# A change to a kernel

A Trainium2 kernel in raw Bass. Each change is traced through the code before it is run; then its result is given, and at the end why.

## The inputs

From the reference program:

~~~python
D_MODEL = 1024
BATCH = 1
SEQ = 256
DEPTH = 2
HEAD_DIM = 64
ROPE_THETA = 10000.0
NORM_EPS = 1e-6
NEG = -1e30
BRANCH_W = D_MODEL // 2
N_BRANCH = 4
NSA_HEADS = BRANCH_W // HEAD_DIM
NSA_KV = 2
NSA_R = NSA_HEADS // NSA_KV
CMP_LEN = 32
CMP_STRIDE = 16
CMP_HIDDEN = 256
SEL_LEN = 64
SEL_TOPK = 16
NSA_WINDOW = 512
SEL_Q_CHUNK = 32
FORCE_BONUS = 1e3
SWA_HEADS = BRANCH_W // HEAD_DIM
SWA_KV = 2
SWA_R = SWA_HEADS // SWA_KV
SWA_WINDOW = 128
Q_BLOCK = 128
CONV_CH = BRANCH_W
CONV_WIDTH = 31
POOL_CH = BRANCH_W
POOL_WINDOWS = (2, 4, 8, 16)
POOL_GROUPS = 4
POOL_GROUP_CH = POOL_CH // POOL_GROUPS
D_FF = ((8 * D_MODEL // 3) + 127) // 128 * 128
FFN_CONV_WIDTH = 3
IN_SIZES = (
    NSA_HEADS * HEAD_DIM,
    3 * 2 * NSA_KV * HEAD_DIM,
    3 * NSA_HEADS,
    SWA_HEADS * HEAD_DIM,
    2 * SWA_KV * HEAD_DIM,
    2 * CONV_CH,
    POOL_CH,
)
IN_COLS = sum(IN_SIZES)
DEPTH_2 = 1
CTX_LEN = 256
GRID_W = 64
SSD_HEADS = 16
SSD_HEAD_DIM = 64
SSD_GROUPS = 2
OFF_Z = 0
def setup_inputs(seed=0):
    out = dict(first_inputs(seed))
    for name, value in second_inputs(seed + 1).items():
        if name != "x":
            out[name + "_2"] = value
    return out
def setup_inputs(seed=0):
    import zlib
    import numpy as np
    out = dict(_drawn_inputs(seed))
    spreads = {}
    factors = {'swa_sinks': 4.641,
     'conv_b': 4.104,
     'conv_ln_b': 8.0,
     'ffn_conv_b': 4.75,
     'ctx_2': 8.0,
     'c_ctx_2': 7.734,
     'b_mod_2': 7.028,
     'conv_b_2': 8.0,
     'a_log_2': 3.998,
     'd_skip_2': 64.0,
     'ssd_norm_g_2': 28.351,
     'q_norm_g_2': 8.0,
     'k_norm_g_2': 8.0,
     'ln1_b_2': 2.768,
     'b_rg_2': 37.259,
     'b_re_2': 64.0,
     'ln2_b_2': 2.76}
    for name, (base, spread) in spreads.items():
        noise = np.random.default_rng([zlib.crc32(name.encode()), seed]).standard_normal(out[name].shape)
        drawn = base * np.exp(spread * noise) if base else spread * noise
        out[name] = jnp.asarray(drawn.astype(out[name].dtype))
    for name, factor in factors.items():
        out[name] = (out[name] * factor).astype(out[name].dtype)
    return out
~~~

## The kernel

This version passes the check below. Parts that the changes do not touch are left out, as marked.

~~~python
from contextlib import ExitStack
import numpy as np
import concourse.bass as bass
import concourse.mybir as mybir
F32 = mybir.dt.float32
ALU = mybir.AluOpType
ACT = mybir.ActivationFunctionType
AX_X = mybir.AxisListType.X
P = 128
T = 256
TT = T // P
D = 1024
KD = D // P
LAYERS = 2
DH = 64
# ... lines 16 to 18 left out
SLOTS = 4
CH = 2048
DFF = 2816
# ... lines 22 to 28 stand in the diff
        out[name] = (at, width)
        at += width
    return out, at
COLS, N_COLS = offsets([
# ... lines 33 to 36 left out
ROWS, N_ROWS = offsets([("mix_post", D), ("ffn_post", D), ("sinks", 8)])
CONST, N_CONST = offsets([
# ... lines 39 to 42 left out
def constants():
    c = np.zeros((P, N_CONST), np.float32)
    def put(name, value):
        at, width = CONST[name]
# ... lines 47 to 73 left out
class Jobs:
    def __init__(self, psum, filled, drained, region=REGION, ring=4):
        self.psum, self.filled, self.drained, self.region, self.ring = psum, filled, drained, region, ring
        self.jobs, self.turn, self.sum, self.next = {}, {}, {}, 0
    def plan(self, name, region=None, drains=1):
        if region is None:
            region, self.next = f"a{self.next % self.ring}", self.next + 1
        before, turn = self.sum.get(region, 0), self.turn.get(region, 0)
        self.jobs[name] = (region, turn + 1, before, before + drains)
        self.turn[region], self.sum[region] = turn + 1, before + drains
    def out(self, name):
        at, width = self.region[self.jobs[name][0]]
        return self.psum[:, at:at + width]
    def claim(self, pe, name):
        region, _, before, _ = self.jobs[name]
        if before:
            pe.wait_ge(self.drained[region], before)
    def fill(self, ins, name):
        ins.then_inc(self.filled[self.jobs[name][0]], 1)
    def wait_filled(self, eng, name):
        region, turn, _, _ = self.jobs[name]
        eng.wait_ge(self.filled[region], turn)
    def drain(self, ins, name):
        ins.then_inc(self.drained[self.jobs[name][0]], 1)
    def wait_drained(self, eng, name):
        region, _, _, after = self.jobs[name]
        eng.wait_ge(self.drained[region], after)
# ... lines 101 to 108 left out
            eng.wait_ge(self.sem, self.n - less)
def bc(ap, shape):
# ... lines 111 to 120 stand in the diff
    jobs.plan("ga")
    for t in range(TT):
# ... lines 123 to 130 left out
    for kv in range(2):
# ... lines 132 to 163 left out
                    jobs.plan(("obT", t), drains=4)
            jobs.plan(("up", n, i))
# ... lines 166 to 174 stand in the diff
        for c in range(2):
            jobs.plan(("down", c, t), f"a{2 * t + c}", drains=2)
BRANCH_ORDER = (2, 0, 3, 1)
def layer_block(nc, l, mem, ring, landed, used, wts, psum, sems, cols_dram, rows_dram, loaded):
    filled = {r: sems(f"filled_{r}") for r in REGION}
    drained = {r: sems(f"drained_{r}") for r in REGION}
    jobs = Jobs(psum, filled, drained)
# ... lines 182 to 223 left out
    small = mem["small"]
    brT, mixT, bglu, cpad, acc, tmp = (mem[k] for k in ("brT", "hT", "bglu", "cpad", "acc", "tmp"))
    cols, rows, const = mem["cols"], mem["rows"], mem["const"]
    def K(name, a=0, b=None):
        at, width = CONST[name]
        return const[:, at + a:at + (width if b is None else b)]
    def C(name, a=0, b=None):
        at, width = COLS[name]
        return cols[:, at + a:at + (width if b is None else b)]
    def R(name):
        at, width = ROWS[name]
        return rows[:, at:at + width]
    ident = K("ident")
# ... lines 237 to 247 left out
    csc = mem["csc"]
    with nc.Block() as block:
        @block.sync
# ... lines 251 to 285 stand in the diff
                    for t in range(TT):
                        if w == "kv":
# ... lines 288 to 295 left out
                        if half == 1 and t == 0:
                            jobs.fill(mm, (w, t))
                    if half == 0:
# ... lines 299 to 305 stand in the diff
                    mm = pe.matmul(jobs.out("ga")[:, 24 * t:24 * t + 24], hT[:, k, t * P:(t + 1) * P],
                                   C("w_ga", 24 * k, 24 * k + 24), start=(k == 0), stop=(k == KD - 1))
# ... lines 308 to 310 left out
            def blocks_fm(name):
                chunk = next_chunk().rearrange("p (k m) -> p k m", k=KD)
                jobs.claim(pe, name)
                for b in range(2):
                    for k in range(KD):
                        mm = pe.matmul(jobs.out(name)[:, b * T:(b + 1) * T], chunk[:, k, b * P:(b + 1) * P], hT[:, k, :],
                                       start=(k == 0), stop=(k == KD - 1))
                        if k == 0:
# ... lines 319 to 327 stand in the diff
            for i in range(2):
                release(blocks_fm(("c", i)))
# ... lines 330 to 336 left out
            for kv in range(2):
                for half in range(2):
                    chunk = next_chunk().rearrange("p (l h) -> p l h", l=8)
# ... lines 340 to 455 left out
            for n in BRANCH_ORDER:
                for half in range(2):
# ... lines 458 to 461 left out
                    chunk = next_chunk().rearrange("p (k n) -> p k n", k=4)
# ... lines 463 to 490 left out
            for c in range(2):
                for half in range(2):
                    chunk = next_chunk().rearrange("p (k n) -> p k n", k=4)
                    for t in range(TT):
                        mm = to_tokens("wo", c, half, t, chunk, mixT)
                    if half == 0:
# ... lines 497 to 506 stand in the diff
            for j in range(FB):
# ... lines 508 to 511 left out
            for i in range(FB // 2):
                chunk = next_chunk().rearrange("p (k n) -> p k n", k=2)
                for k in range(2):
                    pe.wait_ge(f_ready, 2 * i + k + 1)
                    for t in range(TT):
                        for c in range(2):
# ... lines 518 to 522 left out
                            if 2 * i + k == FB - 1:
                                jobs.fill(mm, name)
# ... lines 525 to 533 stand in the diff
            order = Signal(a_order)
            def square(src, out, total, sig):
# ... lines 536 to 547 stand in the diff
            copy_out("ga", small[:, 0:48], jobs.out("ga")[:, 0:48], func=ACT.Sigmoid)
# ... lines 549 to 619 left out
            for t in range(TT):
                jobs.wait_filled(act, ("obT", t))
                for b in range(4):
                    jobs.drain(act.activation(brT[:, 1, b, t * P:(t + 1) * P], jobs.out(("obT", t))[:, b * P:(b + 1) * P], ACT.Silu,
                                              scale=C("ln_g", b, b + 1), bias=C("ln_b", b, b + 1)), ("obT", t))
            def post(kind, c, t):
                name = (kind, c, t)
                jobs.wait_filled(act, name)
                jobs.drain(act.activation(tm[:, t, c * 512:(c + 1) * 512], jobs.out(name), ACT.Copy), name)
                region, _, before, _ = jobs.jobs[name]
                act.wait_ge(drained[region], before + 1)
                jobs.drain(act.activation(jobs.out(name), jobs.out(name), ACT.Square, accum_out=ss4[:, t, c:c + 1]), name)
# ... lines 632 to 637 stand in the diff
            for j in range(FB + 1):
                if j < FB:
# ... lines 640 to 643 left out
                    for b in range(2):
                        n = 2 * j + b
                        act.activation(u[:, b * T:(b + 1) * T], jobs.out(("ffn", j))[:, b * T:(b + 1) * T], ACT.Identity,
                                       scale=C("fw", 3 * n + 2, 3 * n + 3), bias=C("fb", n, n + 1)).then_inc(ffn_init, 1)
                if j >= 1:
                    u = hq[(j - 1) % 2][:, ((j - 1) // 2 % 2) * 512:((j - 1) // 2 % 2) * 512 + 512]
                    jobs.wait_drained(act, ("ffn", j - 1))
                    act.activation(u[:, 0:T], u[:, 0:T], ACT.Gelu_apprx_tanh).then_inc(gelued, 1)
# ... lines 652 to 655 left out
        def _(dve):
            order = Signal(v_order)
            conv = Signal(conv_done)
            def norm_tiles(first):
                for t in range(TT):
                    dve.wait_ge(rstd_ready, first)
                    dve.tensor_scalar(tm[:, t, :], x[:, t, :], rstd[:, t:t + 1], None, ALU.mult).then_inc(normed, 1)
            def scaled_turn(kind, g):
                for c in range(2):
                    for t in range(TT):
                        name = (kind, c, t)
                        jobs.wait_filled(dve, name)
# ... lines 668 to 676 stand in the diff
                tab = [K("rope", 64 * i + 32 * t, 64 * i + 32 * t + 32) for i in range(3)]
# ... lines 678 to 685 left out
                dve.tensor_tensor(dst, dst, rtmp[:, at:at + n * width].rearrange("p (n c) -> p n c", n=n), ALU.add).then_inc(roped, 1)
            for t in range(TT):
                jobs.wait_drained(dve, ("kv", t))
# ... lines 689 to 727 left out
                order.up(dve.tensor_copy(mem["hsum"][:, kv, :, 0:30], h[:, 0, :, 0:30]))
                order.here(dve)
                jobs.drain(dve.tensor_tensor(mem["hsum"][:, kv, :, 0:30], mem["hsum"][:, kv, :, 0:30], h[:, 1, :, 0:30], ALU.add), ("hid", kv))
# ... lines 731 to 745 left out
                        conv.up(dve.tensor_scalar(acc[:, b, :], bglu[:, b, 0:T], w, C("conv_b", b, b + 1), ALU.mult, ALU.add))
# ... lines 747 to 855 left out
            for bi, n in enumerate(BRANCH_ORDER):
                dve.wait_ge(gates_ready, bi + 1)
                for i in range(4):
# ... lines 859 to 868 left out
                    jobs.drain(dve.tensor_tensor(dst, jobs.out(name), g2, ALU.mult), name)
            def residual(kind, g, first):
                for t in range(TT):
                    dve.wait_ge(rstd_ready, first)
# ... lines 873 to 875 left out
                                                      op0=ALU.mult, op1=ALU.mult))
# ... lines 877 to 885 stand in the diff
                for step in (1, 2):
                    for b in range(2):
# ... lines 888 to 893 left out
                        ins = dve.scalar_tensor_tensor(out=u[:, b * T + step:(b + 1) * T], in0=out[:, b * T:(b + 1) * T - step], scalar=w,
                                                       in1=u[:, b * T + step:(b + 1) * T], op0=ALU.mult, op1=ALU.add)
                        if step == 2 and b == 1:
                            jobs.drain(ins, ("ffn", j))
# ... lines 898 to 901 left out
        def _(pool):
# ... lines 903 to 913 left out
            for m in range(4):
                kv = m // 2
                for par in range(2):
                    src = cdT[64 * par:64 * par + 64, m, :].rearrange("p (n r) -> p n r", r=16)
                    for half in range(2):
                        s = src[:, half:half + CMP_N, :].rearrange("p n (l r) -> p l n r", r=2)[:, :, :, par]
                        ps = C("pos", 16 * kv + 8 * half, 16 * kv + 8 * half + 8)[64 * par:64 * par + 64, :]
                        ins = pool.tensor_tensor(flat[64 * par:64 * par + 64, m, 8 * half:8 * half + 8, :], s,
# ... lines 922 to 941 left out
            def post(kind, turn):
# ... lines 943 to 948 left out
                pool.wait_ge(rstd_ready, turn)
# ... lines 950 to 952 left out
            for j in range(FB):
                u = hq[j % 2][:, (j // 2 % 2) * 512:(j // 2 % 2) * 512 + 512]
                pool.wait_ge(gelued, j + 1)
                pool.tensor_tensor(fT[:, j, :], u[:, 0:T], u[:, T:2 * T], ALU.mult).then_inc(f_ready, 1)
# ... lines 957 to 983 stand in the diff
                jobs.plan(("in", s, c, t))
# ... lines 985 to 998 left out
        for half in range(2):
# ... lines 1000 to 1039 left out
def block2(nc, mem, ring, landed, used, wts, psum, sems, cols_dram, rows_dram, ctx_dram, out_dram):
    region = {**{f"a{i}": (i * 512, 512) for i in range(4)}, "s0": (2048, 512), "s1": (2560, 512), "t": (3072, 512), "u": (3584, 512)}
    filled = {r: sems(f"filled2_{r}") for r in region}
    drained = {r: sems(f"drained2_{r}") for r in region}
# ... lines 1044 to 1050 stand in the diff
    xbc_ready = sems("xbc_ready")
    dt_neg, dt_exp, dt_u, dt_ln, dt_ready = (sems(n) for n in ("dt_neg", "dt_exp", "dt_u", "dt_ln", "dt_ready"))
# ... lines 1053 to 1084 left out
    hT, xdt, bcf, z, q, kv, xs, bt, wx, y, kT, qT, p, pt, m, cb = (mem[k] for k in (
        "hT", "xdt", "bcf", "z", "q", "kv", "xs", "bt", "wx", "y", "kT", "qT", "p", "pt", "m", "cb"))
    x, const, cols, rows, sm = mem["x"], mem["const"], mem["cols2"], mem["rows2"], mem["sm"]
# ... lines 1088 to 1094 left out
    ctx_tm = y
    at = [0]
# ... lines 1097 to 1109 stand in the diff
        at2[0] += n
        return sm2[:, at2[0] - n:at2[0]]
# ... lines 1112 to 1126 left out
    aT = mem["aT"]
    combT = mem["combT"]
# ... lines 1129 to 1131 left out
    def C(name, a=0, b=None):
        o, width = COLS2[name]
        return cols[:, o + a:o + (width if b is None else b)]
# ... lines 1135 to 1137 left out
    ident = K("ident")
    first = LAYERS * N_LAYER_CHUNKS
    with nc.Block() as block:
        @block.sync
        def _(sp):
            sp.dma_start(ctx_tm[:, :, :], ctx_dram.rearrange("(t p) d -> p t d", p=P)).then_inc(ctx_in, 16)
# ... lines 1144 to 1150 stand in the diff
                sp.dma_start(out_dram[t * P:(t + 1) * P, :], x[:, t, :]).then_inc(stored, 16)
# ... lines 1152 to 1170 stand in the diff
                for i, b in enumerate(blocks):
                    mm = pe.transpose(out[0:b.shape[1], i * step:i * step + P], b, ident)
# ... lines 1173 to 1190 stand in the diff
                    pe.wait_ge(ctx_in, 16)
                for c in range(2):
# ... lines 1193 to 1201 left out
            def tokens(kind, tiles, names):
                for half in range(2):
                    chunk = next_chunk().rearrange("p (k n) -> p k n", k=4)
                    for tile, name in zip(tiles, names):
                        if half == 0:
                            jobs.claim(pe, name)
                        for k in range(4):
                            mm = pe.matmul(jobs.out(name), hT[:, 4 * half + k, tile * P:(tile + 1) * P], chunk[:, k, :],
                                           start=(half == 0 and k == 0), stop=(half == 1 and k == 3))
                            if k == 0:
                                carry(mm)
# ... lines 1213 to 1219 stand in the diff
            for b in range(DX):
                if b % 2 == 0:
                    chunk = next_chunk().rearrange("p (k m) -> p k m", k=KD)
# ... lines 1223 to 1348 left out
            for i in range(8):
                chunk = next_chunk().rearrange("p (k n) -> p k n", k=2)
                for k in range(2):
                    for t in range(TT):
                        for c in range(2):
                            mm = pe.matmul(jobs.out(("out", t, c)), mixT[:, 2 * i + k, t * P:(t + 1) * P], chunk[:, k, c * 512:(c + 1) * 512],
                                           start=(i == 0 and k == 0), stop=(i == 7 and k == 1))
                            if k == 0:
                                carry(mm)
# ... lines 1358 to 1364 stand in the diff
                    pe.wait_ge(x_normed, t + 1)
                    transpose4(("hf", c, t), [x[:, t, (4 * c + i) * P:(4 * c + i + 1) * P] for i in range(4)])
# ... lines 1367 to 1375 left out
            jobs.wait_drained(pe, "combT")
# ... lines 1377 to 1386 left out
            with pe.Fori(0, EXPERTS // EXPERT_STEP) as step:
                n_chunk = [state["chunk"]]
                def chunk_at(turn_chunks=3 * EXPERT_STEP):
                    c = n_chunk[0]
                    n_chunk[0] += 1
                    pe.wait_ge(landed[c % SLOTS], step * (turn_chunks // SLOTS * 16) + (c // SLOTS + 1) * 16)
                    return ring[:, c % SLOTS, :]
                def expert_in(e):
                    for part, r in enumerate((("s0", "s1"), ("t", "u"))[e % 2]):
                        chunk = chunk_at().rearrange("p (k m) -> p k m", k=KD)
                        pe.wait_ge(drained[r], step * 2 + (jobs.sum[r] + e // 2))
                        for b in range(2):
                            for k in range(KD):
                                mm = pe.matmul(psum[:, region[r][0] + b * T:region[r][0] + (b + 1) * T], chunk[:, k, b * P:(b + 1) * P],
                                               hfT[:, k, :], start=(k == 0), stop=(k == KD - 1))
# ... lines 1402 to 1408 stand in the diff
                    for k in range(2):
                        for t in range(TT):
                            for c in range(2):
                                mm = pe.matmul(psum[:, (2 * t + c) * 512:(2 * t + c + 1) * 512],
                                               m[:, 2 * (e % 2):2 * (e % 2) + 1, k * T + t * P:k * T + (t + 1) * P].rearrange("p a n -> p (a n)"),
                                               chunk[:, k, c * 512:(c + 1) * 512], start=False, stop=False, skip_group_check=True)
# ... lines 1415 to 1429 stand in the diff
            def copy_out(name, dst, src=None, scale=1.0, func=ACT.Copy):
                jobs.wait_filled(act, name)
                jobs.drain(act.activation(dst, jobs.out(name) if src is None else src, func, scale=scale), name)
# ... lines 1433 to 1439 stand in the diff
                if b < DX:
                    jobs.wait_filled(act, ("xbc", b))
                    dst = xbc_xs[:, b, :] if b < 8 else bcf[:, b - 8, :]
                    act.activation(dst, jobs.out(("xbc", b)), ACT.Identity, scale=C("conv_w", 5 * b + 2, 5 * b + 3),
                                   bias=C("conv_b", b, b + 1)).then_inc(conv_init, 1)
                if b >= 1:
                    dst = xbc_xs[:, b - 1, :] if b - 1 < 8 else bcf[:, b - 9, :]
                    jobs.wait_drained(act, ("xbc", b - 1))
                    act.activation(dst, dst, ACT.Silu).then_inc(xbc_ready, 1)
# ... lines 1449 to 1505 left out
            with act.Fori(0, EXPERTS // EXPERT_STEP) as step:
                for e in range(EXPERT_STEP):
                    r = ("s0", "t")[e % 2]
                    act.wait_ge(filled[r], step * 2 + (jobs.turn[r] + e // 2 + 1))
                    if e >= 2:
                        act.wait_ge(hid_raw, step * EXPERT_STEP + (e - 1))
                    act.activation(p[:, e % 2, :], psum[:, region[r][0]:region[r][0] + 512], ACT.Silu).then_inc(drained[r], 1)
                act.wait_ge(hid_raw, step * EXPERT_STEP + EXPERT_STEP)
        @block.vector
        def _(dve):
# ... lines 1516 to 1518 left out
                order.here(dve)
# ... lines 1520 to 1529 stand in the diff
            def scale_in(name, dst, block, v):
                jobs.wait_filled(dve, name)
                jobs.drain(dve.tensor_tensor(dst, jobs.out(name).rearrange("p (b t) -> p b t", b=4),
# ... lines 1533 to 1538 left out
            jobs.drain(dve.tensor_tensor(dtr[:, :, :], jobs.out("dt")[:, 0:128].rearrange("p (i h) -> p i h", i=4),
# ... lines 1540 to 1543 left out
            def taps(b):
# ... lines 1545 to 1547 left out
                for n, k in enumerate((0, 1, 3, 4)):
                    sh = k - 2
                    lo, hi = max(0, -sh), T - max(0, sh)
                    ins = dve.scalar_tensor_tensor(out=dst[:, :, lo:hi], in0=src[:, :, lo + sh:hi + sh], scalar=C("conv_w", 5 * b + k, 5 * b + k + 1),
# ... lines 1552 to 1787 left out
            for t in range(TT):
                ins = dve.tensor_tensor(comb[:, t, :].rearrange("p (g e) -> p g e", g=4), bc(goh[:, t, :].unsqueeze(2), [P, 4, 4]),
# ... lines 1790 to 1817 left out
        def _(pool):
# ... lines 1819 to 1875 left out
            for c in range(2):
                for t in range(TT):
                    jobs.wait_drained(pool, ("hf", c, t))
                    dst = hT[:, 4 * c:4 * c + 4, t * P:(t + 1) * P]
                    pool.tensor_tensor(dst, dst, bc(modT[:, 24 + 4 * c:28 + 4 * c, 0:1], [P, 4, P]), ALU.add).then_inc(shifted, 1)
# ... lines 1881 to 1883 left out
MEM = dict(
# ... lines 1885 to 1900 stand in the diff
            mem1 = {**mem, **{k: first.enter_context(nc.sbuf_tensor(f"sb_{k}", [P, *s], F32)) for k, s in MEM.items()}}
# ... lines 1902 to 1918 stand in the diff
                layer_sems.append(s)
                return s
            with nc.Fori(0, LAYERS) as l:
                layer_block(nc, l, mem1, ring, landed, used, weights, psum, sems, cols, rows, loaded)
                nums = [s.num for s in layer_sems]
                assert nums == list(range(nums[0], nums[-1] + 1))
                nc.all_engine_barrier(sems_to_clear=range(nums[0], nums[-1] + 1))
        with ExitStack() as second:
            mem2 = {**mem, **{k: second.enter_context(nc.sbuf_tensor(f"sb2_{k}", [P, *s], F32)) for k, s in MEM2.items()}}
            def sems2(name):
                return second.enter_context(nc.semaphore(name))
            block2(nc, mem2, ring, landed, used, weights, psum, sems2, cols2, rows2, ctx_in, out)
# ... lines 1931 to 1933 left out
    return np.take(a, idx, axis=axis)
def to_cols(v):
    return v.reshape(-1, P).T
def k_split(w):
    return w.reshape(2, 4, P, 512).transpose(0, 2, 1, 3).reshape(2, P, CH)
def n_split(w):
    return w.reshape(KD, P, -1, 256).transpose(2, 1, 0, 3).reshape(-1, P, CH)
# ... lines 1941 to 1960 stand in the diff
    w2 = i["nsa_cmp_w2"][l].reshape(2, 2, P, DH).transpose(2, 0, 1, 3).reshape(P, 256)
    fields = dict(
        g_mix=to_cols(i["norm_mix_pre"][l]), g_ffn=to_cols(i["norm_ffn_pre"][l]), pos=pos, w2=w2,
        conv_w=i["conv_w"][l].reshape(TAPS, 4, P).transpose(2, 1, 0), conv_b=to_cols(i["conv_b"][l]),
# ... lines 1965 to 1973 left out
def block2_inputs(i):
    pick = lambda a, idx, axis=-1: np.take(a, np.concatenate([np.atleast_1d(v) for v in idx]), axis=axis)
    inner = np.concatenate([np.arange(0, DH, 2), np.arange(1, DH, 2)])
    w = i["w_in_2"][0]
    k_cols = [3616 + h * DH + inner for h in range(4)]
    q_heads = [4 * (2 * (b // 4) + g) + b % 4 for b in range(8) for g in range(2)]
    q_cols = [1024 + h * DH + inner for h in q_heads]
# ... lines 1981 to 1987 stand in the diff
        gu = [[n_split(i[k][0, e]) for k in ("w_gate_2", "w_up_2")] for e in range(e0, e0 + EXPERT_STEP)]
        down = [rows_split(i["w_down_2"][0, e]) for e in range(e0, e0 + EXPERT_STEP)]
# ... lines 1990 to 1997 stand in the diff
    row = np.concatenate([i["ln1_g_2"][0], i["ln1_b_2"][0], i["ln2_g_2"][0], i["ln2_b_2"][0], i["dt_bias_2"][0].reshape(-1),
# ... lines 1999 to 2001 left out
def lay_out(i):
# ... lines 2003 to 2008 stand in the diff
def kernel(**inputs):
# ... lines 2010 to 2015 left out
    build_program(nc, out=out, **args)
    result = run_bass_kernel_spmd(nc, [arrays], core_ids=[0])
    return result.results[0]["out"].reshape(1, T, D)
~~~

## The check

Each version is built for the chip and then run in the instruction-level simulator with its race detector on. The run must end, and the outputs must be finite and agree with the reference within bounds. A version can fail by a data race, a semaphore race, a deadlock, NaN or inf, wrong values, a read of memory that it has not written, or a refusal by the build. The simulator fills memory that was never written with NaN and refuses most reads of bytes that still belong to an earlier tile.

## Change 1, to the kernel above

~~~diff
--- before.py
+++ after.py
@@ -22,7 +22,9 @@
 FB = DFF // P
 TAPS = 31
 CMP_N = 15
-N_LAYER_CHUNKS = 80
+N_LAYER_CHUNKS = 92
+MODS = 6 * KD
+MOD_STEPS = MODS // (4 * LAYERS)
 def offsets(fields):
     at, out = 0, {}
     for name, width in fields:
@@ -111,10 +113,18 @@
     return ap.to_broadcast(shape)
 ATT = [("slc", 0, 0, 384), ("win", 0, 1, 640), ("swa", 1, 2, 896)]
 ITEMS = [(a, t, g) for a in range(3) for t in range(TT) for g in range(2)]
+def plan_mods(jobs, steps):
+    for i in steps:
+        jobs.plan(("mod", i))
+        if i - 1 in steps:
+            jobs.plan(("modT", i - 1))
+EARLY_MODS, LATE_MODS = range(0, 3), range(3, MOD_STEPS)
 def plan_layer(jobs):
+    plan_mods(jobs, EARLY_MODS)
     for c in range(2):
         for t in range(TT):
             jobs.plan(("ht", c, t))
+    jobs.plan(("modT", EARLY_MODS[-1]))
     for w in ("kv", "kv2", "q", "dq"):
         for t in range(TT):
             jobs.plan((w, t))
@@ -166,9 +176,11 @@
     for c in range(2):
         for t in range(TT):
             jobs.plan(("wo", c, t), drains=2)
+    plan_mods(jobs, LATE_MODS)
     for c in range(2):
         for t in range(TT):
             jobs.plan(("hf", c, t))
+    jobs.plan(("modT", LATE_MODS[-1]))
     for j in range(FB):
         jobs.plan(("ffn", j))
     for t in range(TT):
@@ -251,35 +263,70 @@
         def _(sp):
             with sp.Fori(0, N_LAYER_CHUNKS // SLOTS) as turn:
                 for s in range(SLOTS):
-                    sp.wait_ge(used, l * N_LAYER_CHUNKS + turn * SLOTS + (s + 1))
+                    sp.wait_ge(used[s], l * (N_LAYER_CHUNKS // SLOTS) + turn + 1)
                     sp.dma_start(ring[:, s, :], wts[l * N_LAYER_CHUNKS + turn * SLOTS + (s + SLOTS)]).then_inc(landed[s], 16)
         @block.tensor
         def _(pe):
-            state = {"chunk": 0, "owed": False}
+            state = {"chunk": 0, "owed": None}
             def next_chunk():
                 c = state["chunk"]
                 state["chunk"] += 1
                 pe.wait_ge(landed[c % SLOTS], (l * (N_LAYER_CHUNKS // SLOTS) + (c // SLOTS + 1)) * 16)
                 return ring[:, c % SLOTS, :]
             def done_with(ins):
-                ins.then_inc(used, 1)
+                ins.then_inc(used[(state["chunk"] - 1) % SLOTS], 1)
             def carry(ins):
-                if state["owed"]:
-                    ins.then_inc(used, 1)
-                    state["owed"] = False
+                if state["owed"] is not None:
+                    ins.then_inc(used[state["owed"]], 1)
+                    state["owed"] = None
+            def release(name):
+                assert state["owed"] is None
+                state["owed"] = (state["chunk"] - 1) % SLOTS
             def transpose4(name, blocks):
                 jobs.claim(pe, name)
                 out = jobs.out(name)
                 for i, b in enumerate(blocks):
                     n = b.shape[1]
                     mm = pe.transpose(out[0:n, i * P:(i + 1) * P], b, ident)
+                    if i == 0 and len(blocks) > 1:
+                        carry(mm)
                 jobs.fill(mm, name)
-            pe.wait_ge(loaded, 32)
+            def mod(i):
+                name = ("mod", i)
+                jobs.claim(pe, name)
+                for half in range(2):
+                    chunk = next_chunk().rearrange("p (k n) -> p k n", k=4)
+                    for k in range(4):
+                        mm = pe.matmul(jobs.out(name)[0:2, :], mem["cvec"][:, 2 * (4 * half + k):2 * (4 * half + k) + 2], chunk[:, k, :],
+                                       start=(half == 0 and k == 0), stop=(half == 1 and k == 3))
+                        if k == 0:
+                            carry(mm)
+                    if half == 0:
+                        done_with(mm)
+                jobs.fill(mm, name)
+                release(name)
+            def mod_turn(i):
+                jobs.wait_drained(pe, ("mod", i))
+                jobs.claim(pe, ("modT", i))
+                for b in range(4):
+                    mm = pe.matmul(jobs.out(("modT", i))[:, 2 * b:2 * b + 2], mem["mrow"][0:2, i % 2, b * P:(b + 1) * P], ident[0:2, 0:2],
+                                   start=True, stop=True)
+                    if b == 0:
+                        carry(mm)
+                jobs.fill(mm, ("modT", i))
+            def mods(steps):
+                for i in steps:
+                    mod(i)
+                    if i - 1 in steps:
+                        mod_turn(i - 1)
+            pe.wait_ge(loaded, 48)
             pe.wait_ge(params, 32)
+            mods(EARLY_MODS)
             for c in range(2):
                 for t in range(TT):
                     pe.wait_ge(normed, t + 1)
                     transpose4(("ht", c, t), [tm[:, t, (4 * c + i) * P:(4 * c + i + 1) * P] for i in range(4)])
+            mod_turn(EARLY_MODS[-1])
             for w in ("kv", "kv2", "q", "dq"):
                 for half in range(2):
                     chunk = next_chunk().rearrange("p (k n) -> p k n", k=4)
@@ -299,7 +346,7 @@
                         done_with(mm)
                     else:
                         jobs.fill(mm, (w, 1))
-                        state["owed"] = True
+                        release(w)
             jobs.claim(pe, "ga")
             for t in range(TT):
                 for k in range(KD):
@@ -319,9 +366,6 @@
                             carry(mm)
                 jobs.fill(mm, name)
                 return name
-            def release(name):
-                assert not state["owed"]
-                state["owed"] = True
             for t in range(TT):
                 pe.wait_ge(kd_ready, t + 1)
                 transpose4(("cd", t), [kd[:, t, m, :, :].rearrange("p r d -> p (r d)") for m in range(4)])
@@ -497,10 +541,12 @@
                         done_with(mm)
                     else:
                         release(("wo", c, 1))
+            mods(LATE_MODS)
             for c in range(2):
                 for t in range(TT):
                     pe.wait_ge(normed, TT + t + 1)
                     transpose4(("hf", c, t), [tm[:, t, (4 * c + i) * P:(4 * c + i + 1) * P] for i in range(4)])
+            mod_turn(LATE_MODS[-1])
             for c in range(2):
                 for t in range(TT):
                     jobs.wait_drained(pe, ("hf", c, t))
@@ -525,9 +571,9 @@
                 if i < FB // 2 - 1:
                     done_with(mm)
             jobs.wait_filled(pe, ("down", 1, 1))
-            pe.sem_inc(used, 1)
+            pe.sem_inc(used[(state["chunk"] - 1) % SLOTS], 1)
             next_chunk()
-            pe.sem_inc(used, 1)
+            pe.sem_inc(used[(state["chunk"] - 1) % SLOTS], 1)
             assert state["chunk"] == N_LAYER_CHUNKS, state
         @block.scalar
         def _(act):
@@ -536,12 +582,18 @@
                 act.activation(out, src, ACT.Square, accum_out=total).then_inc(sig, 1)
             act.dma_start(cols[:, :], cols_dram[l]).then_inc(params, 16)
             act.dma_start(rows[:, :], rows_dram[l].to_broadcast([P, N_ROWS])).then_inc(params, 16)
-            act.wait_ge(loaded, 32)
+            act.wait_ge(loaded, 48)
             for t in range(TT):
                 square(x[:, t, :], tm[:, t, :], ss[:, t:t + 1], squares)
             def copy_out(name, dst, src=None, scale=1.0, func=ACT.Copy):
                 jobs.wait_filled(act, name)
                 jobs.drain(act.activation(dst, jobs.out(name) if src is None else src, func, scale=scale), name)
+            def mods_out(steps):
+                for i in steps:
+                    if i >= 2:
+                        jobs.wait_filled(act, ("modT", i - 2))
+                    copy_out(("mod", i), mem["mrow"][0:2, i % 2, :], jobs.out(("mod", i))[0:2, :])
+            mods_out(EARLY_MODS)
             for w, at in (("kv", 0), ("kv2", 512), ("q", 1024), ("dq", 1536)):
                 for t in range(TT):
                     copy_out((w, t), proj[:, t, at:at + 512])
@@ -632,6 +684,7 @@
             for c in range(2):
                 for t in range(TT):
                     post("wo", c, t)
+            mods_out(LATE_MODS)
             for t in range(TT):
                 act.wait_ge(x_ready, t + 1)
                 square(x[:, t, :], tm[:, t, :], ss[:, t:t + 1], squares)
@@ -668,9 +721,18 @@
                         jobs.drain(dve.tensor_tensor(
                             hT[:, 4 * c:4 * c + 4, t * P:(t + 1) * P], jobs.out(name).rearrange("p (m t) -> p m t", m=4),
                             bc(C(g, 4 * c, 4 * c + 4).unsqueeze(2), [P, 4, P]), ALU.mult), name)
+            def mods_in(steps):
+                for i in steps:
+                    name = ("modT", i)
+                    at = l * (4 * MOD_STEPS) + 4 * i
+                    jobs.wait_filled(dve, name)
+                    jobs.drain(dve.tensor_tensor(mem["modT"][:, bass.ds(at, 4), :], jobs.out(name)[:, 0:8].rearrange("p (b v) -> p b v", v=2),
+                                                 bc(mem["cond"][:, bass.ds(at + 16, 4)].unsqueeze(2), [P, 4, 2]), ALU.add), name)
             dve.wait_ge(params, 32)
             norm_tiles(1)
+            mods_in(EARLY_MODS[:-1])
             scaled_turn("ht", "g_mix")
+            mods_in(EARLY_MODS[-1:])
             def rope(dst, src, groups, t, at):
                 n, width = groups
                 h = width // 64
@@ -877,9 +939,11 @@
                     order.here(dve)
                     dve.tensor_tensor(x[:, t, :], x[:, t, :], tm[:, t, :], ALU.add).then_inc(x_ready, 1)
             residual("wo", "mix_post", 2)
+            mods_in(LATE_MODS[:-1])
             dve.wait_ge(squares, 2 * TT)
             norm_tiles(3)
             scaled_turn("hf", "g_ffn")
+            mods_in(LATE_MODS[-1:])
             for j in range(FB):
                 u = hq[j % 2][:, (j // 2 % 2) * 512:(j // 2 % 2) * 512 + 512]
                 out = jobs.out(("ffn", j))
@@ -957,27 +1021,25 @@
             pool.wait_ge(rstd_ready, 3)
             post("down", 4)
 HEADS = 16
-MODS = 6 * KD
 DX = 12
 SEQ_TILES = 4
 ALPHA = 2.0 ** 0.25
 LN_EPS = 1e-5
 EXPERTS = 16
 EXPERT_STEP = 4
-N_BLOCK2_CHUNKS = 24 + 2 + 6 + 4 + 4 + 8
-COLS2, N_COLS2 = offsets([("b_mod", MODS), ("conv_w", 5 * DX), ("conv_b", DX), ("ssd_g", 8), ("c", 16), ("w_dt", KD * 32), ("w_r", KD * 20)])
+N_BLOCK2_CHUNKS = 2 + 6 + 4 + 4 + 8
+COLS2, N_COLS2 = offsets([("conv_w", 5 * DX), ("conv_b", DX), ("ssd_g", 8), ("w_dt", KD * 32), ("w_r", KD * 20)])
 ROWS2, N_ROWS2 = offsets([("ln1_g", D), ("ln1_b", D), ("ln2_g", D), ("ln2_b", D), ("dtb", 32), ("alog", 32), ("qn", DH), ("kn", DH),
                           ("br", 20), ("skip", 16)])
 MEM2 = dict(
     hT=(KD, 512), xdt=(4, 1024), bcf=(4, 512), z=(TT, 1024), q=(TT, 1024), kv=(4, 512), xs=(4, 1024), bt=(4, 256),
     wx=(2, 1024), y=(2, 1024), kT=(2, 512), qT=(8, T), p=(2, 512), pt=(2, 512), m=(4, 512), cb=(2, 2, 2, P),
-    cols2=(N_COLS2,), rows2=(N_ROWS2,), sm=(1200,), sm2=(950,), aT=(2, P), combT=(T,),
+    cols2=(N_COLS2,), rows2=(N_ROWS2,), sm=(960,), sm2=(950,), aT=(2, P), combT=(T,),
 )
 STATES = [(0, 0), (1, 0), (2, 0), (1, 1), (0, 1), (3, 1)]
 UNITS = [(t, g, quad) for t in range(TT) for g in range(2) for quad in range(2)]
 HEAD_ITEMS = [(t, b, g) for t in range(TT) for b in range(8) for g in range(2)]
 def plan_block2(jobs):
-    jobs.plan("mod")
     for s in range(2):
         for c in range(2):
             for t in range(TT):
@@ -1044,7 +1106,6 @@
     jobs = Jobs(psum, filled, drained, region, ring=3)
     plan_block2(jobs)
     params, ctx_in = sems("params2"), sems("ctx_in")
-    silu_c = sems("silu_c")
     mod_ready = sems("mod_ready")
     shifted = sems("shifted")
     conv_init = sems("conv_init")
@@ -1097,13 +1158,12 @@
     def small(n):
         at[0] += n
         return sm[:, at[0] - n:at[0]]
-    modT = small(96).rearrange("p (b v) -> p b v", v=2)
-    cvec = small(16)
+    modT = mem["modT"]
     dtr, dt, dtA, tmp_a, tmp_b = (small(128).rearrange("p (i h) -> p i h", i=4) for _ in range(5))
     acs = small(256).rearrange("p (i h) -> p i h", i=4)
     expA = small(32)
     ssq, rq = small(16), small(16)
-    assert at[0] <= 1200
+    assert at[0] <= 960
     sm2 = mem["sm2"]
     at2 = [0]
     def small2(n):
@@ -1144,7 +1204,7 @@
             left = N_BLOCK2_CHUNKS + 3 * EXPERTS - SLOTS
             with sp.Fori(0, left // SLOTS) as turn:
                 for s in range(SLOTS):
-                    sp.wait_ge(used, turn * SLOTS + (first + s + 1))
+                    sp.wait_ge(used[s], turn + (first // SLOTS + 1))
                     sp.dma_start(ring[:, s, :], wts[turn * SLOTS + (first + s + SLOTS)]).then_inc(landed[s], 16)
             for t in range(TT):
                 sp.wait_ge(x_normed, TT + t + 1)
@@ -1152,19 +1212,21 @@
             sp.wait_ge(stored, 16 * TT)
         @block.tensor
         def _(pe):
-            state = {"chunk": first, "owed": False}
+            state = {"chunk": first, "owed": None}
             def next_chunk():
                 c = state["chunk"]
                 state["chunk"] += 1
                 pe.wait_ge(landed[c % SLOTS], (c // SLOTS + 1) * 16)
                 return ring[:, c % SLOTS, :]
             def carry(ins):
-                if state["owed"]:
-                    ins.then_inc(used, 1)
-                    state["owed"] = False
+                if state["owed"] is not None:
+                    ins.then_inc(used[state["owed"]], 1)
+                    state["owed"] = None
+            def done_with(ins):
+                ins.then_inc(used[(state["chunk"] - 1) % SLOTS], 1)
             def owe():
-                assert not state["owed"]
-                state["owed"] = True
+                assert state["owed"] is None
+                state["owed"] = (state["chunk"] - 1) % SLOTS
             def transpose4(name, blocks, step=P):
                 jobs.claim(pe, name)
                 out = jobs.out(name)
@@ -1173,18 +1235,6 @@
                     if i == 0 and len(blocks) > 1:
                         carry(mm)
                 jobs.fill(mm, name)
-            pe.wait_ge(silu_c, 1)
-            jobs.claim(pe, "mod")
-            for n in range(MODS // 2):
-                chunk = next_chunk().rearrange("p (k m) -> p k m", k=KD)
-                for b in range(2):
-                    for k in range(KD):
-                        mm = pe.matmul(jobs.out("mod")[:, (2 * n + b) * 2:(2 * n + b) * 2 + 2], chunk[:, k, b * P:(b + 1) * P],
-                                       cvec[:, 2 * k:2 * k + 2], start=(k == 0), stop=(k == KD - 1))
-                if n < MODS // 2 - 1:
-                    mm.then_inc(used, 1)
-            jobs.fill(mm, "mod")
-            owe()
             for s in range(2):
                 src = (ctx_tm, x)[s]
                 if s == 0:
@@ -1213,7 +1263,7 @@
                         if half == 1:
                             jobs.fill(mm, name)
                     if half == 0:
-                        mm.then_inc(used, 1)
+                        done_with(mm)
                     else:
                         owe()
             tokens("kv", range(SEQ_TILES), [("kv", i) for i in range(SEQ_TILES)])
@@ -1358,7 +1408,7 @@
                             if i == 7 and k == 1:
                                 jobs.fill(mm, ("out", t, c))
                 if i < 7:
-                    mm.then_inc(used, 1)
+                    done_with(mm)
             owe()
             for c in range(2):
                 for t in range(TT):
@@ -1402,7 +1452,7 @@
                                 if b == 0 and k == 0:
                                     carry(mm)
                         mm.then_inc(filled[r], 1)
-                        owe()
+                        state["owed"] = (n_chunk[0] - 1) % SLOTS
                 def expert_out(e):
                     chunk = chunk_at().rearrange("p (k n) -> p k n", k=2)
                     pe.wait_ge(hid_ready, step * EXPERT_STEP + (e + 1))
@@ -1415,15 +1465,15 @@
                                 if k == 0 and t == 0 and c == 0:
                                     carry(mm)
                     mm.then_inc(hid_used, 1)
-                    owe()
+                    state["owed"] = (n_chunk[0] - 1) % SLOTS
                 expert_in(0)
                 for e in range(EXPERT_STEP):
                     if e + 1 < EXPERT_STEP:
                         expert_in(e + 1)
                     expert_out(e)
                 pe.wait_ge(hid_used, step * EXPERT_STEP + EXPERT_STEP)
-                pe.sem_inc(used, 1)
-                state["owed"] = False
+                pe.sem_inc(used[state["owed"]], 1)
+                state["owed"] = None
         @block.scalar
         def _(act):
             order = Signal(a_order)
@@ -1433,7 +1483,6 @@
             act.dma_start(cols[:, :], cols_dram).then_inc(params, 16)
             act.dma_start(rows[:, :], rows_dram.to_broadcast([P, N_ROWS2])).then_inc(params, 16)
             act.wait_ge(params, 32)
-            act.activation(cvec, C("c"), ACT.Silu).then_inc(silu_c, 1)
             for i in range(SEQ_TILES):
                 copy_out(("kv", i), kv[:, i, :])
             for b in range(DX + 1):
@@ -1520,10 +1569,6 @@
             def tt(out, a, b, op):
                 chain(dve.tensor_tensor(out, a, b, op))
             dve.wait_ge(params, 32)
-            jobs.wait_filled(dve, "mod")
-            jobs.drain(dve.tensor_tensor(modT[:, :, :], jobs.out("mod")[:, 0:96].rearrange("p (b v) -> p b v", v=2),
-                                         bc(C("b_mod").unsqueeze(2), [P, MODS, 2]), ALU.add), "mod")
-            jobs.wait_drained(dve, "mod")
             dve.tensor_scalar(modT[:, 8:16, :], modT[:, 8:16, :], 1.0, None, ALU.add).then_inc(mod_ready, 1)
             dve.tensor_scalar(modT[:, 32:40, :], modT[:, 32:40, :], 1.0, None, ALU.add).then_inc(mod_ready, 1)
             dve.wait_ge(mod_ready, 2)
@@ -1885,16 +1930,16 @@
     tm=(TT, D), hT=(KD, T), proj=(TT, 2048), gates=(8192,), qTs=(3, 4, T), rkT=(3, T), sg=(2, 512),
     hidk=(2, 2, 16), hidv=(2, P), kblk=(32,), vblk=(512,), sc=(2, 4, T), pt=(2, 2, 4, P), small=(192,),
     brT=(4, 4, T), bglu=(4, T + TAPS - 1), cpad=(4, 16 + T), acc=(4, T), tmp=(2, 512), psum_a=(16 + T,), psum_b=(16 + T,),
-    csc=(2, P), cpT=(2, P), hsum=(2, 2, 32), cols=(N_COLS,), rows=(N_ROWS,),
+    csc=(2, P), cpT=(2, P), hsum=(2, 2, 32), mrow=(2, 512), cols=(N_COLS,), rows=(N_ROWS,),
 )
-def build_program(nc, x_in, ctx_in, weights, cols, rows, cols2, rows2, const, out):
+def build_program(nc, x_in, ctx_in, cond, weights, cols, rows, cols2, rows2, const, out):
     with ExitStack() as ctx:
-        keep = dict(x=(TT, D), const=(N_CONST,))
+        keep = dict(x=(TT, D), const=(N_CONST,), cond=(16 + MODS,), cvec=(16,), modT=(MODS, 2))
         mem = {k: ctx.enter_context(nc.sbuf_tensor(f"sb_{k}", [P, *s], F32)) for k, s in keep.items()}
         ring = ctx.enter_context(nc.sbuf_tensor("ring", [P, SLOTS, CH], F32))
         psum = ctx.enter_context(nc.psum_tensor("psum", [P, 4096], F32))
         landed = [ctx.enter_context(nc.semaphore(f"landed_{s}")) for s in range(SLOTS)]
-        used = ctx.enter_context(nc.semaphore("used"))
+        used = [ctx.enter_context(nc.semaphore(f"used_{s}")) for s in range(SLOTS)]
         loaded = ctx.enter_context(nc.semaphore("loaded"))
         zeroed = ctx.enter_context(nc.semaphore("zeroed"))
         with ExitStack() as first:
@@ -1902,17 +1947,22 @@
             with nc.Block() as block:
                 @block.sync
                 def _(sp):
+                    sp.dma_start(mem["cond"][:, :], cond).then_inc(loaded, 16)
                     sp.dma_start(mem["x"][:, :, :], x_in.rearrange("(t p) d -> p t d", p=P)).then_inc(loaded, 16)
                     sp.dma_start(mem["const"][:, :], const).then_inc(loaded, 16)
                     for s in range(SLOTS):
                         sp.dma_start(ring[:, s, :], weights[s]).then_inc(landed[s], 16)
+                @block.scalar
+                def _(act):
+                    act.wait_ge(loaded, 48)
+                    act.activation(mem["cvec"][:, :], mem["cond"][:, 0:16], ACT.Silu).then_inc(zeroed, 1)
                 @block.gpsimd
                 def _(pool):
                     pool.memset(mem1["hidv"][:, :, :], 0.0).then_inc(zeroed, 1)
                     pool.memset(mem1["kblk"][:, :], 0.0).then_inc(zeroed, 1)
                     pool.memset(mem1["bglu"][:, :, 0:TAPS - 1], 0.0).then_inc(zeroed, 1)
                     pool.memset(mem1["cpad"][:, :, 0:16], 0.0).then_inc(zeroed, 1)
-                    pool.wait_ge(zeroed, 4)
+                    pool.wait_ge(zeroed, 5)
             layer_sems = []
             def sems(name):
                 s = first.enter_context(nc.semaphore(name))
@@ -1941,20 +1991,21 @@
 def rows_split(w):
     return w.reshape(-1, 2, P, D).transpose(0, 2, 1, 3).reshape(-1, P, CH)
 def layer_inputs(l, i):
+    mod = [k_split(i["w_mod_2"][0][:, (l * MOD_STEPS + j) * 512:(l * MOD_STEPS + j + 1) * 512]) for j in range(MOD_STEPS)]
     w = i["w_in"][l]
     kv = w[:, 512:1280]
     gate_val = i["ffn_w_up"][l].reshape(D, 2, FB, P).transpose(0, 2, 1, 3).reshape(D, 2 * DFF)
     br = i["w_branch"][l]
     br = {0: pairs(br[0], DH, 0), 1: br[1], 2: br[2], 3: pairs(br[3], DH, 0)}
     chunks = [
-        k_split(kv[:, 0:512]), k_split(np.concatenate([kv[:, 512:768], w[:, 1816:2072]], 1)),
+        *(mod[j] for j in EARLY_MODS), k_split(kv[:, 0:512]), k_split(np.concatenate([kv[:, 512:768], w[:, 1816:2072]], 1)),
         k_split(pairs(w[:, 0:512], DH)), k_split(pairs(w[:, 1304:1816], DH)),
         n_split(w[:, 3096:3608]), n_split(w[:, 2072:2584]),
         i["nsa_cmp_w1"][l].reshape(2, 2, 8, P, 256).transpose(0, 1, 3, 2, 4).reshape(4, P, CH),
         n_split(w[:, 2584:3096]),
         n_split(i["w_gate"][l]),
         *[br[n].reshape(4, P, 2, 512).transpose(2, 1, 0, 3).reshape(2, P, CH) for n in BRANCH_ORDER],
-        k_split(i["w_o"][l][:, 0:512]), k_split(i["w_o"][l][:, 512:1024]),
+        k_split(i["w_o"][l][:, 0:512]), k_split(i["w_o"][l][:, 512:1024]), *(mod[j] for j in LATE_MODS),
         n_split(gate_val), rows_split(i["ffn_w_down"][l]), np.zeros((1, P, CH), np.float32),
     ]
     pos = i["nsa_cmp_pos"][l].reshape(2, 16, 2, DH).transpose(2, 3, 0, 1).reshape(P, 32)
@@ -1981,7 +2032,7 @@
     wo = i["w_out_2"][0]
     o_rows = [np.arange(1024)] + [1024 + h * DH + np.arange(DH) for h in q_heads]
     q = pick(w, q_cols)
-    chunks = [n_split(i["w_mod_2"][0]), k_split(np.concatenate([pick(w, k_cols), w[:, 3872:4128]], 1)), n_split(w[:, 2048:3584]),
+    chunks = [k_split(np.concatenate([pick(w, k_cols), w[:, 3872:4128]], 1)), n_split(w[:, 2048:3584]),
               k_split(q[:, 0:512]), k_split(q[:, 512:1024]), k_split(w[:, 0:512]), k_split(w[:, 512:1024]),
               rows_split(pick(wo, o_rows, 0))]
     for e0 in range(0, EXPERTS, EXPERT_STEP):
@@ -1990,8 +2041,8 @@
         chunks += [*gu[0], *gu[1], down[0], *gu[2], down[1], *gu[3], down[2], down[3]]
     k_pack = lambda a: a.reshape(KD, P, -1).transpose(1, 0, 2)
     fields = dict(
-        b_mod=to_cols(i["b_mod_2"][0]), conv_w=i["conv_w_2"][0].reshape(5, DX, P).transpose(2, 1, 0), conv_b=to_cols(i["conv_b_2"][0]),
-        ssd_g=to_cols(i["ssd_norm_g_2"][0]), c=np.stack([to_cols(i["c_2"][0]), to_cols(i["c_ctx_2"])], -1),
+        conv_w=i["conv_w_2"][0].reshape(5, DX, P).transpose(2, 1, 0), conv_b=to_cols(i["conv_b_2"][0]),
+        ssd_g=to_cols(i["ssd_norm_g_2"][0]),
         w_dt=k_pack(w[:, 3584:3616]), w_r=k_pack(np.concatenate([i["w_rg_2"][0], i["w_re_2"][0]], 1)),
     )
     packed = np.concatenate([fields[name].reshape(P, width) for name, (_, width) in COLS2.items()], 1)
@@ -2003,6 +2054,7 @@
     layers = [layer_inputs(l, i) for l in range(LAYERS)]
     chunks2, packed2, row2 = block2_inputs(i)
     return dict(
+        cond=np.concatenate([np.stack([to_cols(i["c_2"][0]), to_cols(i["c_ctx_2"])], -1).reshape(P, 16), to_cols(i["b_mod_2"][0])], 1),
         x_in=i["x"][0], ctx_in=i["ctx_2"][0], weights=np.concatenate([layers[0][0], layers[1][0], chunks2]),
         cols=np.stack([v[1] for v in layers]), rows=np.stack([v[2] for v in layers]), cols2=packed2, rows2=row2, const=constants(),
     )
~~~

### Trace

1. Diff in order.
   - `N_LAYER_CHUNKS` goes from 80 to 92. `MODS` = 48 and `MOD_STEPS` = 48 // 8 = 6.
   - `plan_mods` adds ring jobs before `ht` and before `hf`, and `jobs.plan` adds one `modT` job after each.
   - `used` becomes four semaphores, one per ring slot. `owed` now holds a slot number or None.
   - The layer's `transpose4` now carries. `mod` and `mod_turn` are new, and the `loaded` waits go to 48.
   - ACT gets `mods_out`, writing `mrow`. DVE gets `mods_in`, writing `modT` at an offset that depends on `l`.
   - Block 2 loses job `mod`, `silu_c`, `cvec` and its own `modT`. `sm` shrinks to 960 and `cols2` shrinks.
   - `cond`, `cvec` and `modT` join the kept memory; `mrow` joins `MEM`. The first block gains a DMA and an activation.
   - The host side reorders the chunks and packs `cond`.

2. Chunk counts. Six steps of two chunks add 12, so 80 + 12 = 92, and 92 / 4 = 23 turns. Block 2 keeps 2+6+4+4+8 = 24 chunks, and `left` = 24 + 48 - 4 = 68, which is 17 turns. `first` = 184, with 184 // 4 = 46. The last load is 16·4 + 184 + 3 + 4 = 255, and the weights hold 184 + 24 + 48 = 256. The expert loop starts at chunk 208, slot 0, and 12 chunks per step keep the slots fixed.

3. Per-slot `used`. In layer l SP waits for `used[s] >= 23l + turn + 1`.
   - Turn 0, slot 0: one increment, from `done_with` after chunk 0; then chunk 4 loads.
   - Middle, l=0, turn 11: 12 increments release slot s for chunk 48+s.
   - Last, l=1, turn 22: 46, then chunks 184 to 187 load.
   - Block 2, turn 0: 47, the count after chunk 184+s.

   Can a later use of a slot stand in for an earlier one? No: PE needs `landed` for that later use, and that DMA follows the wait. The final increments use `(state["chunk"] - 1) % SLOTS`, which is slot 2 after chunk 90 and slot 3 after the dummy chunk 91.

4. Owed slots. `mod(0)` releases chunk 0 with `done_with` and owes slot 1. `mod(1)` carries slot 1 at k=0 of chunk 2, gives slot 2 back, and owes slot 3. `mod_turn(0)` carries slot 3. `mod(2)` gives back chunk 4's slot 0 and owes slot 1, and `mod_turn(1)` carries that. The assertion in `release` holds each time. The carrying instruction is a later matmul; the Trainium skill, on TensorE, states that MATMULs start and complete in program order, so the reads of the old chunk are over. No instruction gets both carry and fill: transposes carry on i=0 only with more than one block, `mod_turn` carries on b=0 and fills on b=3.

5. Expert loop. `owe()` would read the frozen `state["chunk"]`, so it is replaced by `(n_chunk[0] - 1) % SLOTS`. The slots run 0,1,2,3,0 and so on, each carried by the next chunk's first matmul. The last is slot 3 (chunk 219), given by `pe.sem_inc(used[state["owed"]], 1)` after the `hid_used` wait. On entry nothing is owed, because the `hf` transposes carry it. The loop's increments balance at three per slot per step.

6. Early jobs by bank: mod0 a0, mod1 a1, modT0 a2, mod2 a3, modT1 a0, ht a1 a2 a3 a0, modT2 a1, kv a2. The PE order is the same. Is there a cycle? ht(0,1) claims a2 and needs modT0 drained by DVE. DVE does that after `norm_tiles(1)`, which has already issued both `normed` increments and needs only the squares that ACT issues before `mods_out`. ht(1,0) needs mod2 drained by ACT, whose wait is modT0 filled. ht(1,1) needs modT1 drained, which DVE does before `scaled_turn`. modT2 needs ht(0,0) drained, which comes before DVE's last `mods_in`. No edge points back.

7. Late jobs, with wo in r to r+3: mod3 r, mod4 r+1, modT3 r+2, mod5 r+3, modT4 r, hf r+1 onward, modT5 r+1. ACT drains all wo jobs twice in `post` before `mods_out`, so claims pass. DVE waits for modT3 and modT4 after `residual` has signalled `x_ready`. ACT's late copies need only PE. ACT then reaches the squares, `rstd_ready` reaches 3, and `norm_tiles(3)` goes on. The added ring jobs total 12, so `ffn` keeps its old banks before `down`. The middle jobs move by two banks; their plan lines are left out, and counts are computed per region.

8. `mrow` reuse. mod2 overwrites slot 0 after `jobs.wait_filled(act, ("modT", 0))`. mod3 waits for modT1, mod4 for modT2, mod5 for modT3: each is the last reader of that slot. At the next layer the barrier closes it.

9. Values and shapes. `mod`: stationary [128,2], moving [128,512], output [2,512] in one bank. `k_split` row 512·half + 128·k + p meets `cvec` pair 4·half + k, and `cond` is packed as (P,8,2). `mod_turn`: K=2, [2,128] against `ident[0:2,0:2]` gives [128,2] in columns 2b. Four `start=True` matmuls in one bank clear bits but not data, as the Trainium skill's PSUM page states, and none accumulates afterwards. `at` = 24l + 4i matches column (6l+i)·512; the largest slice is 44 to 48 in `modT` and 60 to 64 in `cond`. DVE takes one PSUM input and one SBUF input, a legal pair.

10. First writers. `cvec` comes from the first block after `loaded` 48, and `pool.wait_ge(zeroed, 5)` counts it with the four memsets. PE and ACT wait for all three load DMAs. DVE reads `cond` only after a modT fill, behind PE's wait. An unseen wait on `loaded` elsewhere cannot be judged. `modT` is whole after l=1: 12 steps of 4 blocks.

11. Block 2. Removed waits: `silu_c`, and filled and drained for `mod`. DVE's in-place +1 now follows the all-engine barrier that ends layer 1, and `mod_ready` 2 still guards it. PE still waits for `ctx_in`; `x` is settled by the barrier. Ring-of-three jobs shift by one bank. The expert accumulation runs `start=False` on a0 to a3; its seeding is in left-out lines, so written-bits there stay a small doubt.

12. Space in floats. Old `MEM2`: 41338. New: 41034 plus 176 kept = 41210. Layer side without `cols`: 39040, plus 176 = 39216; the printed `cols` fields come to about 800, giving about 40020, below the old peak. `sm`: 640+256+32+32 = 960, which meets the assertion.

13. Weighing. No fault follows from the printed lines. The riskiest new access is the `mrow` overwrite in `mods_out`, closed by `jobs.wait_filled(act, ("modT", i - 2))`. What remains is the bank shift in unseen job plans and unseen chunk releases. The forecast is a pass.

Verdict before the run: it passes the check (chance of passing: 86 in 100).

### Result

The version passed the check.

## Why change 1 passed

A near version was refused by the build:

~~~text
AssertionError: ran out of SBUF while allocating tensor sb2_combT (dt.float32[128, 256]); need 1024B, have 864B (base=228480, top=229344)
  line 2068, in kernel: build_program(nc, out=out, **args)
  line 1977, in build_program: mem2 = {**mem, **{k: second.enter_context(nc.sbuf_tensor(f"sb2_{k}", [P, *s], F32)) for k, s in MEM2.items()}}
~~~

From that version to this one:

~~~diff
--- before.py
+++ after.py
@@ -1035,5 +1035,5 @@
     hT=(KD, 512), xdt=(4, 1024), bcf=(4, 512), z=(TT, 1024), q=(TT, 1024), kv=(4, 512), xs=(4, 1024), bt=(4, 256),
     wx=(2, 1024), y=(2, 1024), kT=(2, 512), qT=(8, T), p=(2, 512), pt=(2, 512), m=(4, 512), cb=(2, 2, 2, P),
-    cols2=(N_COLS2,), rows2=(N_ROWS2,), sm=(1200,), sm2=(950,), aT=(2, P), combT=(T,),
+    cols2=(N_COLS2,), rows2=(N_ROWS2,), sm=(960,), sm2=(950,), aT=(2, P), combT=(T,),
 )
 STATES = [(0, 0), (1, 0), (2, 0), (1, 1), (0, 1), (3, 1)]
@@ -1164,5 +1164,5 @@
     expA = small(32)
     ssq, rq = small(16), small(16)
-    assert at[0] <= 1200
+    assert at[0] <= 960
     sm2 = mem["sm2"]
     at2 = [0]
~~~

The tightest place is SBUF in the second block. The change makes `cond`, `cvec` and `modT` permanent: 64 + 16 + 96 = 176 floats per partition. Dropping `b_mod` and `c` from `COLS2` gives back only 48 + 16 = 64. The remaining 112 floats are 448 bytes, more than was spare, so at least the 160 bytes beyond it must come from scratch; this version takes them from `sm`, which no longer holds `modT` and `cvec`. What it still holds is 640 + 256 + 32 + 32 = 960 floats, so `sm=(960,)` fits exactly and satisfies `assert at[0] <= 960`.

The near version differs only in keeping `sm=(1200,)` and its assertion. The message reports base 228480 and top 229344: 864 bytes are left where `sb2_combT` needs 1024, so it is 160 short. The 240 floats taken from `sm` are 960 bytes. The base becomes 227520, 1824 bytes remain, and 800 are left after `combT`. By the same count the earlier kernel had 288 spare, which 448 more would exceed.

The rule is the builder's allocation limit, given by the message.

In the order of work, `jobs.wait_filled(act, ("modT", i - 2))` protects the two `mrow` slots, and the per-slot `used` waits protect the ring.

On a chip. No chip run of this version is shown, and a pass in the simulator leaves that open.

The trace in hindsight. The forecast was right. Step 12 decides the case that the near version exposes. Its 41034 + 176 = 41210 floats against the old 41338 recount correctly, as does 960 for `sm`; being 512 bytes under a version that fitted is enough. It did not say that with 1200 the sum is 41450, above the old one. Steps 3 to 8 close slot counts, ring order and `mrow` reuse, and recount correctly.

Step 12's 800 for the layer's `cols` was an estimate over left-out fields. Steps 7, 10 and 11 left open unseen plans, a `loaded` wait and the seeding of the expert sums; the pass settles these for the simulator only.

To carry over. When small buffers move from a phase's scratch into memory kept for the whole kernel, add up the phase that was fullest, in bytes, and check that the scratch they left was shrunk by as much as the sum needs.
